# A change to a kernel

A Trainium2 kernel in raw Bass. Each change is traced through the code before it is run; then its result is given, and at the end why.

## The inputs

From the reference program:

~~~python
D_MODEL = 1024
BATCH = 1
SEQ = 128
DEPTH = 2
DEC_BATCH = 1
DEC_SEQ = 256
PAST_LEN = 128
GRID_W = 64
HA = 4
DHA = 64
A_W = HA * 2 * DHA
POOL_WINDOWS = (2, 4, 8, 16)
POOL_G = 4
POOL_GC = 128
POOL_W = POOL_G * POOL_GC
HC = 8
KVC = 2
REPC = HC // KVC
DHC = 64
WINDOW = 128
C_W = HC * DHC
N_BRANCH = 3
BRANCH_W = 512
QBLK = 128
SPLITS = (A_W, A_W, A_W, POOL_W, C_W, KVC * DHC, KVC * DHC)
IN_W = sum(SPLITS)
ROPE_BASE = 10000.0
ROT_HALF = 32
D_FF = 2816
N_EXP = 8
TOP_K = 2
D_FF_E = 1408
N_DENSE = (DEPTH + 1) // 2
N_MOE = DEPTH // 2
EPS = 1e-6
NEG_INF = -1e30
kernel_name = "hybrid_diffusion_prefix_step"
F32 = jnp.float32
_drawn_inputs = setup_inputs
def setup_inputs(seed: int = 0) -> dict:
    key = jax.random.key(seed)
    ks = iter(jax.random.split(key, 40))
    def nrm(shape, scale=1.0):
        return jax.random.normal(next(ks), shape, F32) * scale
    def gain(shape):
        return 1.0 + nrm(shape, 0.05)
    D = D_MODEL
    return {
        "x_prompt": nrm((BATCH, SEQ, D)),
        "x_sample": nrm((DEC_BATCH, DEC_SEQ, D)),
        "cache_diff_k": nrm((DEC_BATCH, DEPTH, PAST_LEN, HA, 2, DHA)),
        "cache_diff_v": nrm((DEC_BATCH, DEPTH, PAST_LEN, HA, 2 * DHA)),
        "cache_win_k": nrm((DEC_BATCH, DEPTH, PAST_LEN, KVC, DHC)),
        "cache_win_v": nrm((DEC_BATCH, DEPTH, PAST_LEN, KVC, DHC)),
        "c": nrm((DEC_BATCH, D)),
        "c_ctx": nrm((D,)),
        "w_ada": nrm((DEPTH, D, 6 * D), 0.5 * D ** -0.5),
        "b_ada": nrm((DEPTH, 6 * D), 0.01),
        "norm1_g": gain((DEPTH, D)),
        "norm2_g": gain((DEPTH, D)),
        "w_in": nrm((DEPTH, D, IN_W), D ** -0.5),
        "w_gate": nrm((DEPTH, D, N_BRANCH * D), D ** -0.5),
        "lam_p": nrm((DEPTH, 4, DHA), 0.1),
        "subln_g": gain((DEPTH, 2 * DHA)),
        "w_pool": nrm((DEPTH, POOL_G, POOL_GC, POOL_GC), POOL_GC ** -0.5),
        "pool_scale": gain((DEPTH, POOL_W)),
        "sink": nrm((DEPTH, HC), 0.5),
        "w_branch": nrm((DEPTH, N_BRANCH, BRANCH_W, D), BRANCH_W ** -0.5),
        "w_out": nrm((DEPTH, D, D), D ** -0.5),
        "w_ff_gate": nrm((N_DENSE, D, D_FF), D ** -0.5),
        "w_ff_up": nrm((N_DENSE, D, D_FF), D ** -0.5),
        "w_ff_down": nrm((N_DENSE, D_FF, D), D_FF ** -0.5),
        "w_router": nrm((N_MOE, D, N_EXP), D ** -0.5),
        "w_ex_gate": nrm((N_MOE, N_EXP, D, D_FF_E), D ** -0.5),
        "w_ex_up": nrm((N_MOE, N_EXP, D, D_FF_E), D ** -0.5),
        "w_ex_down": nrm((N_MOE, N_EXP, D_FF_E, D), D_FF_E ** -0.5),
        "final_g": gain((D,)),
    }
def setup_inputs(seed=0):
    import zlib
    import numpy as np
    out = dict(_drawn_inputs(seed))
    spreads = {}
    factors = {'cache_win_k': 3.122,
     'cache_win_v': 3.073,
     'b_ada': 2.898,
     'subln_g': 4.454,
     'pool_scale': 4.079,
     'sink': 22.681,
     'norm2_g': 2.674}
    for name, (base, spread) in spreads.items():
        noise = np.random.default_rng([zlib.crc32(name.encode()), seed]).standard_normal(out[name].shape)
        drawn = base * np.exp(spread * noise) if base else spread * noise
        out[name] = __import__('jax').numpy.asarray(drawn.astype(out[name].dtype))
    for name, factor in factors.items():
        out[name] = (out[name] * factor).astype(out[name].dtype)
    return out
~~~

## The kernel

This version passes the check below. Parts that the changes do not touch are left out, as marked.

~~~python
import math
from contextlib import ExitStack
import numpy as np
import concourse.bass as bass
from concourse import mybir
F32 = mybir.dt.float32
F32R = mybir.dt.float32r
ALU = mybir.AluOpType
ACT = mybir.ActivationFunctionType
X = mybir.AxisListType.X
P = 128
D = 1024
KD = D // P
DEPTH = 2
BLK = 3
T = BLK * P
GRID_W = 64
HA, DHA = 4, 64
HC, KVC, DHC = 8, 2, 64
# ... lines 20 to 23 left out
IN_W = 3 * A_COLS + 512 + HC * DHC + 2 * KVC * DHC
# ... lines 25 to 32 left out
N_WIN = IN_W // 256
# ... lines 34 to 39 left out
CHUNKS = (512, 512, 384)
# ... lines 41 to 49 left out
assert ADA_AT[-1] == DEPTH * N_ADA // 2 and ADA_AT[4] % RING == 0 == sum(ADA_SLOTS[4:]) % RING
UNITS_AT = [ADA_AT[4] + N_MIX, ADA_AT[6] + 2 * N_MIX + N_HALF * UNIT]
BASE = (ADA_AT[2], UNITS_AT[0] + N_HALF * UNIT)
EARLY = ADA_SLOTS[0] - RING
ADA_STEPS = {2: tuple(range(10)), 3: tuple(range(10)), 4: (1, 3, 5, 7, 9, 10), 5: (1, 3, 5, 7, 9)}
# ... lines 55 to 64 stand in the diff
    ident = np.eye(P, dtype=np.float32)
    pool = np.zeros((P, 4, T + 2 * P), np.float32)
    def mean_minus_self(n, w):
        m = np.zeros((n, n), np.float32)
        for t in range(n):
            lo, hi = max(t - w // 2, 0), min(t + w - w // 2, n)
            m[lo:hi, t] = np.float32(1.0) / np.float32(hi - lo)
# ... lines 72 to 91 left out
    before = (q[:, None] < q[None, :]).astype(np.float32)
    slots = np.broadcast_to(np.arange(P, dtype=np.float32), (P, P))
# ... lines 94 to 100 left out
def prefix_step_kernel(nc, a, outs, const):
    y_prompt, y_sample, new_dk, new_dv, new_wk, new_wv = outs
    ctx = ExitStack()
    with ctx:
        top = [(nc.sbuf_base + 31) // 32 * 32]
        sb_end = nc.sbuf_base + nc.sbuf_bytes_remaining
        def at(name, cols, offset, dt=F32, shape=None):
            return nc.alloc_sbuf_tensor_at(name, [P] + list(shape or [cols]), dt, offset=offset)
        def place(name, shape, dt=F32):
            n = int(np.prod(shape)) * 4
            t = nc.alloc_sbuf_tensor_at(name, [P] + list(shape), dt, offset=top[0])
            top[0] += (n + 31) // 32 * 32
            return t
        def sem(name):
            return ctx.enter_context(nc.semaphore(name))
# ... lines 116 to 123 left out
        hhi = place("hhi", [KD, T], F32R)
        hlo_at = top[0]
        hlo = place("hlo", [KD, T], F32R)
# ... lines 127 to 130 left out
        oraw_at = top[0]
# ... lines 132 to 167 left out
        vtok = place("vtok", [BLK, 640])
        utok_at = top[0]
        utok = place("utok", [BLK, 512])
        qTA = place("qTA", [4, T])
# ... lines 172 to 178 stand in the diff
        pooled = at("pooled", 4 * T, utok_at, shape=[4, T])
        ebuf = at("ebuf", 4 * T, utok_at, shape=[2, 2, T])
        osq = at("osq", 4 * T, gbuf_at, shape=[4, T])
        ctxk = at("ctxk", 768, gbuf_at, shape=[768])
        kcd = at("kcd", 768, gbuf_at + 3072, shape=[BLK, 256])
        vrows = at("vrows", 2 * P, gbuf_at, shape=[DEPTH, P])
        lamrow = at("lamrow", 512, gbuf_at + 1024, shape=[DEPTH * 2, 2, DHA])
        lamprod = at("lamprod", 256, gbuf_at + 3072, shape=[DEPTH * 2, DHA])
# ... lines 187 to 210 left out
        NQ = MAX_TASKS + 2
# ... lines 212 to 216 left out
        tk = at("tk", 6 * NQ, tk_at, shape=[6, NQ])
        rowx_at = tk_at + (24 * NQ + 31) // 32 * 32
        rowx = at("rowx", 2 * BLK * N_EXP, rowx_at, shape=[2, BLK, N_EXP])
        assert rowx_at + 8 * BLK * N_EXP <= oraw_at
# ... lines 221 to 227 stand in the diff
        mask = cst[:, C_MASK:C_ROPE].rearrange("p (i k) -> p i k", i=2)
        rope = cst[:, C_ROPE:C_TRI].rearrange("p (b c i) -> p b c i", b=2, c=2)
        tri = cst[:, C_TRI:C_POOL]
        ps = ctx.enter_context(nc.psum_tensor("ps", [P, 8, 512], F32))
# ... lines 232 to 234 left out
        hi_done, lo_done, mm_done = sem("hi_done"), sem("lo_done"), sem("mm_done")
# ... lines 236 to 242 left out
        sil_zeroed, silc_ready, pick_ready = sem("sil_zeroed"), sem("silc_ready"), sem("pick_ready")
        sqs_done, mod_done = sem("sqs_done"), sem("mod_done")
# ... lines 245 to 250 stand in the diff
        s_done, nmax_done, e_done, p_done = sem("s_done"), sem("nmax_done"), sem("e_done"), sem("p_done")
        tp_done, pt_evac, pv_done, o_evac = sem("tp_done"), sem("pt_evac"), sem("pv_done"), sem("o_evac")
# ... lines 253 to 281 left out
        def gate_slot(l, o, half, j):
            return BASE[l] + N_WIN + 6 * o + 3 * half + j + sum(ADA_SLOTS[2 * l + 2:2 * l + 2 + min(o, 2)])
# ... lines 284 to 294 left out
        def win_slot(l, s):
            return BASE[l] + s - (l == 0 and s < 3)
# ... lines 297 to 299 left out
        def ada_raw(n):
            if n < RING or n >= ADA_SLOTS[0]:
                return raw[:, n % RING, :]
            n -= RING
# ... lines 304 to 320 stand in the diff
            else:
                eng.wait_ge(raw_in[n % RING], more + 32 * raw_turn(n))
        block = ctx.enter_context(nc.Block())
        @block.sync
        def _(sp):
            def halves(n, dst, src, axis_cols=None):
                prior = n - RING if n >= ADA_SLOTS[0] + RING else n % RING if n >= ADA_SLOTS[0] else -1
                if prior in of_ada:
                    sp.wait_ge(mm_done, prior + 1)
                elif prior >= 0:
                    sp.wait_ge(lo_done, split_count(prior + 1))
                for i in range(2):
                    sp.dma_start(dst[i], src[i]).then_inc(early_in[n - RING] if RING <= n < ADA_SLOTS[0] else
                                                          raw_in[n % RING], 16)
            def k_by_cols(n, w, k, c0, width):
# ... lines 336 to 341 stand in the diff
                    d = raw[:, j, :].rearrange("p (w k c) -> p w k c", w=2, k=KD)
# ... lines 343 to 349 left out
                for dst, src in pieces:
                    sp.dma_start(dst, src).then_inc(raw_in[j], 16)
            def modulation(phase):
                for i in range(ADA_SLOTS[phase]):
                    l, c = divmod(ADA_AT[phase] + i, N_ADA // 2)
                    k_by_cols(ada_slot(phase, i), a["w_ada"][l], KD, 256 * c, 256)
# ... lines 356 to 359 left out
            for l in range(DEPTH):
# ... lines 361 to 367 stand in the diff
                    for half in range(2):
                        for j in range(2):
                            k_by_cols(gate_slot(l, o, half, j), a["w_gate"][l], KD,
                                      br * D + 512 * half + 256 * j, 256)
                        k_by_cols(branch_slot(l, o, half), a["w_branch"][l, br], 4, 512 * half, 512)
                for j in range(4):
                    k_by_cols(out_slot(l, j), a["w_out"][l], KD, 256 * j, 256)
                if l == 0:
                    n0 = UNITS_AT[l]
                    with sp.Fori(0, N_HALF) as u:
# ... lines 378 to 380 left out
                        for s in range(UNIT):
                            sp.wait_ge(lo_done, u * UNIT + split_count(n0 + s - RING + 1))
# ... lines 383 to 388 left out
            def expert_slot(w, s):
                j = s % MRAW
                if s < E_GU:
                    c, which, kh = s // 4, s % 4 // 2, s % 2
                    d = mraw[j][:, 0:E_USED[s]].rearrange("p (k c) -> p k c", k=4)
                    src = w[which][:, 4 * kh:4 * kh + 4, 512 * c:512 * c + CHUNKS[c]]
                else:
# ... lines 396 to 399 left out
                    src = w[2][:, f[0]:f[-1] + 1, :]
                sp.dma_start(d, src).then_inc(mraw_in[j], 16)
            for s in range(MRAW):
                if s < RING:
                    sp.wait_ge(lo_done, split_count(n0 + s - RING + 1))
                if s == RING:
                    sp.wait_ge(o_ready, 3 * DEPTH)
# ... lines 407 to 409 left out
            with sp.Fori(0, last) as q:
                w, after = [expert(sp.value_load(tasks[0:1, bass.ds(i, 1)], min_val=0, max_val=N_EXP - 1))
                            for i in (q, q + 1)]
                for s in range(MRAW, E_UNIT + MRAW):
                    sp.wait_ge(lo_done, q * E_UNIT + split_count(n0 + s - MRAW + 1))
                    expert_slot(w if s < E_UNIT else after, s % E_UNIT)
            w = expert(sp.value_load(tasks[0:1, bass.ds(last, 1)], min_val=0, max_val=N_EXP - 1))
            for s in range(MRAW, E_UNIT):
                sp.wait_ge(lo_done, last * E_UNIT + split_count(n0 + s - MRAW + 1))
# ... lines 419 to 494 left out
        def _(pe):
            def mm3(out, s, m, first, last, **kw):
                pe.matmul(out, s[0], m[0], start=first, stop=False, **kw)
                pe.matmul(out, s[0], m[1], start=False, stop=False, **kw)
                return pe.matmul(out, s[1], m[0], start=False, stop=last, **kw)
            def slot(n, k):
                return [w[:, n % RING, :].rearrange("p (k c) -> p k c", k=k) for w in (whi, wlo)]
            def ada_product(phase, i):
# ... lines 503 to 509 left out
                mm.then_inc(mm_done, 1)
            def ada_end(phase):
                n = 2 * ADA_SLOTS[phase]
                pe.wait_ge(ada_row, phase + 1)
                for c in range(2):
                    mm = pe.matmul(ps[:, 7, 256 + 32 * c:256 + 32 * c + n], adarow[:, c * P:(c + 1) * P], pick[:, 0:n],
                                   start=True, stop=True)
                mm.then_inc(ada_turned, 1)
# ... lines 518 to 538 left out
            def residual_turned(b):
                if b == 0:
                    pe.wait_ge(res_done, 16)
                for k in range(KD):
                    mm = pe.transpose(ps[:, 2 * b + k // 4, (k % 4) * P:(k % 4 + 1) * P],
# ... lines 544 to 594 stand in the diff
                pe.wait_ge(poolm_in, 16 * (l + 1))
                pe.wait_ge(tr_evac, N_TR * (l + 1))
                for g in range(4):
                    u = [utok[:, b, g * P:(g + 1) * P] for b in range(BLK)]
# ... lines 599 to 683 left out
            def wide(l, n, w, x):
# ... lines 685 to 698 left out
                mm.then_inc(mm_done, 1)
            def branch(l, o):
                for half in range(2):
                    i = 6 * l + 2 * o + half
                    for j in range(2):
                        n = gate_slot(l, o, half, j)
                        pe.wait_ge(lo_done, split_count(n + 1))
# ... lines 706 to 712 stand in the diff
                    n = branch_slot(l, o, half)
                    pe.wait_ge(lo_done, split_count(n + 1))
# ... lines 715 to 728 left out
                    mm.then_inc(mm_done, 1)
            def out_projection(l):
# ... lines 731 to 733 left out
                for half in range(2):
                    pe.wait_ge(merged_ready, 2 * l + half + 1)
                    for n in first:
                        if half == 0:
                            pe.wait_ge(lo_done, split_count(n + 1))
                        w = slot(n, KD)
                        for j in range(2):
# ... lines 741 to 743 left out
                            if half:
                                mm.then_inc((half_done, mm_done)[j], 1)
                for j in range(2, 4):
                    n = out_slot(l, j)
                    if l == 1 and j == 2:
                        pe.wait_ge(merge_done, 6 * DEPTH)
# ... lines 750 to 752 left out
                    pe.wait_ge(lo_done, split_count(n + 1))
# ... lines 754 to 931 left out
        def _(act):
            copy = ACT.Copy
            def hi(n):
                if n in of_ada:
                    return
                raw_wait(act, n)
                if n >= RING:
                    act.wait_ge(mm_done, n - RING + 1)
                act.activation(whi[:, n % RING, :], raw[:, n % RING, :], copy).then_inc(hi_done, 1)
            def ada_rows(phase):
                act.wait_ge(mm_done, ada_slot(phase, ADA_SLOTS[phase] - 1) + 1)
                act.activation(adarow[:, :], ps[:, 7, 0:256], copy).then_inc(ada_row, 1)
            def ada_end(phase):
                a0, a1 = ADA_AT[phase], ADA_AT[phase + 1]
                dst = turned[:, :, :, :].rearrange("p l n v -> p (l n v)")[:, 4 * a0:4 * a1]
                act.wait_ge(ada_turned, phase + 1)
                act.activation(dst.rearrange("p (i c v) -> p c i v", c=2, v=2),
                               ps[:, 7, 256:320].rearrange("p (c i v) -> p c i v", c=2, v=2)[:, :, 0:a1 - a0, :], copy
                               ).then_inc(ada_read, 1)
            def square(m0, m1):
                act.activation(macc[:, m0:m1, :], xT[:, m0:m1, :], ACT.Square).then_inc(sq_done, 1)
            def root(i):
                act.wait_ge(ssq_done, i + 1)
                act.activation(rcol[:, 0, :], ps[:, 4:4 + BLK, 0], ACT.Sqrt, scale=1.0 / D, bias=epsc[:, 0:1]).then_inc(rms_done, 1)
            def residual_turned(b):
                act.wait_ge(x2_tr, b + 1)
                act.activation(xtok2[:, b, :], ps[:, 2 * b:2 * b + 2, :].rearrange("p a c -> p (a c)"), copy).then_inc(x2_ev, 1)
            def modulate(i):
                l, which = i // 2, i % 2
                sh = (SH1, SH2)[which]
                for p in range(4):
# ... lines 963 to 967 left out
                    for v, t in ((0, slice(P, T)), (1, slice(0, P))):
                        act.activation(macc[:, k, t], macc[:, k, t], ACT.Identity,
                                       scale=amul[:, l, which, k, v:v + 1],
# ... lines 971 to 973 left out
                    if i < 3:
# ... lines 975 to 1022 stand in the diff
                act.activation(pooled[:, :, :], ps[:, 4:8, 0:T], copy).then_inc(pool_ev, 1)
            def pool_out(l):
                act.wait_ge(pooly_mm, l + 1)
                for g in range(4):
                    x = act.activation(oraw[:, g, :], ps[:, 4 + g, 0:T], copy, scale=cols[:, l, R_PS + g:R_PS + g + 1])
                    x.then_inc(chain_p, 1)
                act.wait_ge(chain_p, 4 * (l + 1))
                act.activation(ohi[:, :, :], oraw[:, :, :], copy).then_inc(oh_done, 1)
            def attention(l, kind):
# ... lines 1032 to 1043 left out
                def pt_copy(i):
# ... lines 1045 to 1049 left out
                    act.activation(pt[:, n % 2, 0:nk], ps[:, 4 + n % 2, 0:nk], copy).then_inc(pt_evac, 1)
                def o_copy(h):
# ... lines 1052 to 1058 stand in the diff
                exps(0)
                for t in range(12):
                    if t + 1 < 12:
                        exps(t + 1)
                    if t >= 10 and kind == 0:
                        hi(gate_slot(l, kind + 1, 0, t - 10))
# ... lines 1065 to 1075 left out
                if kind == 0:
                    act.activation(osq[:, :, :], oraw[:, :, :], ACT.Square).then_inc(osq_done, 1)
                    act.wait_ge(oss_done, l + 1)
                    act.activation(osq[:, 3, :], ps[:, 4, 0:T], ACT.Sqrt, scale=1.0 / P, bias=epsc[:, 0:1]).then_inc(orms_done, 1)
                else:
                    o_high(l, kind)
            def o_high(l, kind):
                if kind == 0:
                    act.wait_ge(on_done, l + 1)
                act.wait_ge(mm_done, branch_slot(l, kind, 1) + 1)
                act.activation(ohi[:, :, :], oraw[:, :, :], copy).then_inc(oh_done, 1)
            def gate_out(l, o, half, j):
                n = gate_slot(l, o, half, j)
                act.wait_ge(mm_done, n + 1)
# ... lines 1090 to 1092 left out
                act.activation(gbuf[:, 2 * j:2 * j + 2, :], pair(gate_pair(l, n)), ACT.Tanh, scale=0.5).then_inc(gate_evac, 1)
            def units():
                n0 = UNITS_AT[0]
                with act.Fori(0, N_HALF) as u:
                    def unit_hi(s):
                        act.wait_ge(raw_in[s % RING], u * (32 * UNIT // RING) + 32 * raw_turn(n0 + s))
                        act.wait_ge(mm_done, u * UNIT + (n0 + s - RING + 1))
                        used = len(DOWN[s - GU]) * D if GU <= s < UNIT else SLOT
                        act.activation(whi[:, s % RING, 0:used], raw[:, s % RING, 0:used], copy).then_inc(hi_done, 1)
                    for s in range(UNIT):
                        unit_hi(s + 2)
                        if s < GU:
                            act.wait_ge(mm_done, u * UNIT + (n0 + s + 1))
# ... lines 1106 to 1122 left out
            def expert_task(q, more):
# ... lines 1124 to 1141 left out
                act.activation(ysb[:, 0:512], ps[:, 4, :], copy).then_inc(ya_ev, 1)
            def experts():
                act.activation(fin[:, 1, 0:1], epsc[:, :], copy).then_inc(ya_ev, 1)
# ... lines 1145 to 1160 left out
            for r, src in ((R_BADA, a["b_ada"]), (R_N1, a["norm1_g"]), (R_N2, a["norm2_g"]), (R_PS, a["pool_scale"]),
                           (R_SUB, a["subln_g"])):
                n = src.shape[1] // P
                act.dma_start(vrows[r:r + n, :, :], src.rearrange("l (r c) -> r l c", c=P)).then_inc(init_in, 16)
            for r, src in ((R_C, a["c"][0]), (R_CTX, a["c_ctx"]), (R_FIN, a["final_g"])):
                n = src.shape[0] // P
                act.dma_start(vrows[r:r + n, 0, :], src.rearrange("(r c) -> r c", c=P)).then_inc(init_in, 16)
# ... lines 1168 to 1174 left out
            act.activation(cols[:, 0, :], ps[:, 6, 0:R_END], copy).then_inc(v_ev, 1)
            act.activation(cols[:, 1, 0:R_C], ps[:, 6, P:P + R_C], copy).then_inc(v_ev, 1)
# ... lines 1177 to 1182 left out
            for b in range(BLK):
                act.wait_ge(x_tr, b + 1)
                act.activation(xT[:, :, b * P:(b + 1) * P],
                               ps[:, 2 * b:2 * b + 2, :].rearrange("p a (k t) -> p (a k) t", t=P), copy).then_inc(x_ev, 1)
# ... lines 1187 to 1191 left out
            ada_end(0)
            hi(win_slot(0, 0))
            act.wait_ge(mods_ready, 1)
            for l in range(DEPTH):
                b0 = BASE[l]
# ... lines 1197 to 1214 stand in the diff
                    if o:
                        attention(l, o - 1)
                    for half in range(2):
                        for j in range(2):
                            n = gate_slot(l, o, half, j)
                            hi(n + 2)
# ... lines 1221 to 1226 left out
                for half in range(2):
                    k = slice(4 * half, 4 * half + 4)
                    act.wait_ge(mm_done, gate_slot(l, 2, 1, 1) + 1)
                    act.wait_ge(merge_done, 6 * l + 5 + half)
                    act.activation(hhi[:, k, :], macc[:, k, :], copy, scale=0.5).then_inc(mh_done, 1)
                for j in range(4):
                    if l == 1 and j == 2:
                        act.wait_ge(g2_tr, 1)
                        act.activation(adarow[0:KD, :], ps[0:KD, 7, 0:2 * P], copy).then_inc(g2_ready, 1)
# ... lines 1236 to 1249 left out
                else:
                    act.wait_ge(rt_rows, 1)
                    act.activation(lrow[:, :], ps[:, 7, 0:T], copy).then_inc(lrow_ready, 1)
                    for b in range(BLK):
                        act.wait_ge(h2_tr, b + 1)
                        act.activation(h2tok[:, b, :], ps[:, 2 * b:2 * b + 2, :].rearrange("p a c -> p (a c)"), copy
                                       ).then_inc(h2_ev, 1)
# ... lines 1257 to 1263 stand in the diff
            def link(ins):
                count[0] += 1
                ins.then_inc(chain_v, 1)
                dve.wait_ge(chain_v, count[0])
            def lo(n):
                if n in of_ada:
                    return
                dve.wait_ge(hi_done, split_count(n + 1))
                dve.tensor_tensor(wlo[:, n % RING, :], raw[:, n % RING, :], whi[:, n % RING, :].bitcast(F32),
                                  ALU.subtract).then_inc(lo_done, 1)
# ... lines 1274 to 1295 left out
            def h_low(i, p):
                k = slice(2 * p, 2 * p + 2)
                dve.wait_ge(hf_done, 4 * i + p + 1)
                dve.tensor_tensor(hlo[:, k, :], macc[:, k, :], hhi[:, k, :].bitcast(F32), ALU.subtract).then_inc(h_ready, 1)
# ... lines 1300 to 1310 left out
            def modulations(l, c0, c1, norms, read):
                dve.wait_ge(ada_read, read)
                b = cols[:, l, R_BADA + c0:R_BADA + c1].unsqueeze(2).to_broadcast([P, c1 - c0, 2])
                m = mods[:, l, c0:c1]
                link(dve.tensor_tensor(m, turned[:, l, c0:c1, :], b, ALU.add))
# ... lines 1316 to 1318 left out
                    link(dve.tensor_tensor(amul[:, l, which], amul[:, l, which],
                                           cols[:, l, g:g + KD].unsqueeze(2).to_broadcast([P, KD, 2]), ALU.mult))
# ... lines 1321 to 1331 stand in the diff
                              for i in range(2))
                    a1, a2 = x[:, :, :, 0, :], x[:, :, :, 1, :]
                    dve.tensor_tensor(t1, a2, si, ALU.mult)
                    link(dve.tensor_tensor(t2, a1, si, ALU.mult))
                    dve.tensor_tensor(a1, a1, co, ALU.mult)
# ... lines 1337 to 1349 stand in the diff
                            if g == 1 and i == 1:
                                x.then_inc(rope_done, 1)
# ... lines 1352 to 1399 left out
            def merge(l, o, half):
                dve.wait_ge(mm_done, branch_slot(l, o, half) + 1)
                dve.wait_ge(gate_evac, 12 * l + 4 * o + 2 * half + 2)
                dst = macc[:, 4 * half:4 * half + 4, :]
                if o == 0:
                    dve.scalar_tensor_tensor(dst, gbuf[:, :, :], 1.0, ps[:, 4:8, 0:T], ALU.add, ALU.mult).then_inc(merge_done, 1)
# ... lines 1406 to 1426 left out
            def router():
# ... lines 1428 to 1459 left out
                index = slotc[:, P:P + NQ].unsqueeze(2).to_broadcast([P, NQ, 8])
# ... lines 1461 to 1576 left out
            def units():
                n0 = UNITS_AT[0]
                with dve.Fori(0, N_HALF) as u:
                    def unit_lo(s):
                        used = len(DOWN[s - GU]) * D if GU <= s < UNIT else SLOT
                        dve.wait_ge(hi_done, u * UNIT + split_count(n0 + s + 1))
                        dve.tensor_tensor(wlo[:, s % RING, 0:used], raw[:, s % RING, 0:used],
                                          whi[:, s % RING, 0:used].bitcast(F32), ALU.subtract).then_inc(lo_done, 1)
# ... lines 1585 to 1595 left out
                    for m in range(KD):
                        if m < KD - 1:
                            dve.wait_ge(down_m, u * (KD - 1) + (m + 1))
                        else:
                            dve.wait_ge(mm_done, u * UNIT + (n0 + UNIT))
# ... lines 1601 to 1613 left out
            dve.memset(rope_t[:, :, :], 0.0).then_inc(unit_done, 8)
# ... lines 1615 to 1619 left out
            dve.tensor_reduce(pick[:, :], ident.rearrange("p (j v) -> p v j", v=32), X, ALU.add).then_inc(pick_ready, 1)
# ... lines 1621 to 1628 left out
            dve.wait_ge(lam_done, DEPTH)
# ... lines 1630 to 1636 left out
            lo(win_slot(0, 0))
            for l in range(DEPTH):
                b0 = BASE[l]
# ... lines 1640 to 1649 stand in the diff
                    if o == 2:
                        o_low(l, o)
                    for half in range(2):
                        for j in range(2):
                            lo(gate_slot(l, o, half, j) + 2)
# ... lines 1655 to 1690 left out
def kernel(**inputs):
# ... lines 1692 to 1702 left out
    outs = [nc.dram_tensor(f"out_{i}_dram", s, F32, kind="ExternalOutput").ap() for i, s in enumerate(_OUTS)]
# ... lines 1704 to 1706 left out
~~~

## The check

Each version is built for the chip and then run in the instruction-level simulator with its race detector on. The run must end, and the outputs must be finite and agree with the reference within bounds. A version can fail by a data race, a semaphore race, a deadlock, NaN or inf, wrong values, a read of memory that it has not written, or a refusal by the build. The simulator fills memory that was never written with NaN and refuses most reads of bytes that still belong to an earlier tile.

## Change 1, to the kernel above

~~~diff
--- before.py
+++ after.py
@@ -55,10 +55,12 @@
 assert all(2 + len(ADA_STEPS[p]) == ADA_SLOTS[p] <= 16 for p in ADA_STEPS)
 SQS = (1, 2, 2 + N_HALF, 3 + N_HALF)
 SQ0 = (0, 5, 5 + 5 * N_HALF, 10 + 5 * N_HALF)
-WIN = (0, 1, 2, 3, 8, 9, 10, 4, 5, 6, 7)
-N_ROT = 7
-WIN_INC = N_WIN + 1
-N_TR = N_ROT + 1
+PROJ = ((0, 512), (512, 512), (2048, 512), (2560, 256), (1024, 512), (1536, 512))
+Q_A, K_A, Q_C, KV_C, V_A, U_B = range(len(PROJ))
+PROJ_SLOTS = ((0, 1), (2, 3), (4, 5), (6,), (7, 8), (9, 10))
+N_ROT = 4
+WIN_INC = 3 * len(PROJ) - 1
+N_TR = 8
 R_BADA, R_N1, R_N2, R_PS, R_SUB, R_C, R_CTX, R_FIN, R_END = 0, 48, 56, 64, 68, 69, 77, 85, 93
 SH1, SC1, G1, SH2, SC2, G2 = (8 * i for i in range(6))
 def shape_constants():
@@ -172,7 +174,7 @@
         kTA = place("kTA", [4, 512])
         qTC = place("qTC", [4, T])
         kTC = place("kTC", [2, 512])
-        stage = place("stage", [2, BLK, 256])
+        stage = place("stage", [BLK, 512])
         ctxv = place("ctxv", [640])
         assert top[0] <= sb_end, (top[0], sb_end)
         pt = at("pt", 2 * T, stage_off := top[0] - 2560 - 2 * BLK * 256 * 4, shape=[2, T])
@@ -221,7 +223,7 @@
         assert 5632 + 8 * KF * P <= 3 * 4 * 4 * T and 4 * SLOT * (MRAW - RING) + 12 * D <= top[0] - shared
         ssum = at("ssum", 2 * T, olo_at, shape=[2, T])
         rcmp = at("rcmp", 2 * BLK * 64, gbuf_at, shape=[2, BLK, 64])
-        rope_t = at("rope_t", 256, oraw_at, shape=[2, 128])
+        rope_t = at("rope_t", 512, oraw_at, shape=[2, 256])
         assert top[0] <= sb_end, (top[0], sb_end)
         assert shared + 2 * KF * T * 4 + 6144 <= sb_end
         ident = cst[:, 0:P]
@@ -245,6 +247,7 @@
         sq_done, ssq_done, xn_done, hf_done = sem("sq_done"), sem("ssq_done"), sem("xn_done"), sem("hf_done")
         h_ready = sem("h_ready")
         win_evac, rope_done, tr_done, tr_evac = sem("win_evac"), sem("rope_done"), sem("tr_done"), sem("tr_evac")
+        proj_block = sem("proj_block")
         layer_in = [sem(f"layer_in{l}") for l in range(DEPTH)]
         poolm_in, kv_out = sem("poolm_in"), sem("kv_out")
         pool_mm, pool_ev, pooly_mm = sem("pool_mm"), sem("pool_ev"), sem("pooly_mm")
@@ -304,17 +307,18 @@
             return early_hi[:, n, :] if n < RING else early_lo[:, n - RING, :]
         def split_count(n):
             return n - sum(x < n for x in of_ada)
-        def win_turn(l, i):
-            return WIN_INC * l + i + 1 + (i >= 6)
+        def evac_turn(l, u, b):
+            return WIN_INC * l + 3 * u + b + 1 - (u > KV_C)
+        def block_turn(l, u, b):
+            return 2 * (len(PROJ) - 1) * l + 2 * (u - (u > KV_C)) + b + 1
         def gate_pair(l, n):
-            return (n - gate_slot(l, 0, 0, 0) + 1) % 2
-        def win_out(s, b=None):
-            if s < 2:
-                out = ps[:, 3 * s:3 * s + 3, 0:256]
-            else:
-                out = ps[:, 2 * (s % 2):2 * (s % 2) + 2, :].rearrange("p a c -> p (a c)")[:, 0:BLK * 256].rearrange(
-                    "p (b c) -> p b c", b=BLK)
-            return out if b is None else out[:, b, :]
+            return (n - gate_slot(l, 0, 0, 0)) % 2
+        def proj_out(u):
+            return ps[:, 3 * (u % 2):3 * (u % 2) + 3, 0:PROJ[u][1]]
+        def turned_banks(ti):
+            if ti % 2 == 0:
+                return (0, 1) if ti in (0, 4) else (3, 4)
+            return (2, 6) if ti in (1, 5) else (5, 6)
         def raw_wait(eng, n, more=0):
             if RING <= n < ADA_SLOTS[0]:
                 eng.wait_ge(early_in[n - RING], 32)
@@ -336,6 +340,13 @@
                 d = ada_raw(n)[:, 0:k * width].rearrange("p (k c) -> p k c", k=k)
                 s = w.rearrange("(k p) c -> p k c", p=P)[:, :, c0:c0 + width]
                 halves(n, [d[:, 0:k // 2], d[:, k // 2:k]], [s[:, 0:k // 2], s[:, k // 2:k]])
+            def projection_slot(l, s):
+                u = [s in x for x in PROJ_SLOTS].index(True)
+                c0, width = PROJ[u]
+                if u == KV_C:
+                    k_by_cols(win_slot(l, s), a["w_in"][l], KD, c0, width)
+                else:
+                    k_by_cols(win_slot(l, s), a["w_in"][l, 512 * PROJ_SLOTS[u].index(s):][0:512], 4, c0, width)
             def unit_slot(w, s):
                 j = s % RING
                 if s < GU:
@@ -361,7 +372,7 @@
                 for s in range(N_WIN):
                     if l == 0 and s == 3:
                         modulation(1)
-                    k_by_cols(win_slot(l, s), a["w_in"][l], KD, 256 * WIN[s], 256)
+                    projection_slot(l, s)
                 for o, br in enumerate(ORDER):
                     if o:
                         modulation(2 * l + o + 1)
@@ -544,51 +555,62 @@
                                       xT[:, k, b * P:(b + 1) * P], ident)
                 mm.then_inc(x2_tr, 1)
             def rot_transposes(l, ti):
-                r = N_TR * l + ti
-                pe.wait_ge(rope_done, N_ROT * l + ti + 1)
-                if r >= 1:
-                    pe.wait_ge(tr_evac, r)
-                for c in range(2):
+                pe.wait_ge(rope_done, N_ROT * l + ti // 2 + 1)
+                if ti % 2 and (l or ti > 1):
+                    pe.wait_ge(tr_evac, N_TR * l + ti - 1)
+                for c, bank in enumerate(turned_banks(ti)):
                     for b in range(BLK):
-                        src = kcd[:, b, c * P:(c + 1) * P] if ti == 6 else stage[:, ti % 2, b, c * P:(c + 1) * P]
-                        mm = pe.transpose(ps[:, 4 + c, b * P:(b + 1) * P], src, ident)
+                        x = 256 * (ti % 2) + c * P
+                        src = kcd[:, b, c * P:(c + 1) * P] if ti == 6 else stage[:, b, x:x + P]
+                        mm = pe.transpose(ps[:, bank, b * P:(b + 1) * P], src, ident)
                 mm.then_inc(tr_done, 1)
             def input_projection(l):
-                def window(s, ks):
-                    n = win_slot(l, s)
-                    w = slot(n, KD)
-                    for b in range(BLK):
-                        for k in ks:
-                            mm = mm3(win_out(s, b), [h[:, k, b * P:(b + 1) * P] for h in (hhi, hlo)],
-                                     [x[:, k, :] for x in w], k == 0, k == KD - 1)
-                    if KD - 1 in ks:
-                        mm.then_inc(mm_done, 1)
+                def products(u, b, ks):
+                    s = PROJ_SLOTS[u][ks[0] // 4 if len(PROJ_SLOTS[u]) == 2 else 0]
+                    w = slot(win_slot(l, s), 4 if len(PROJ_SLOTS[u]) == 2 else KD)
+                    for k in ks:
+                        kw = k % 4 if len(PROJ_SLOTS[u]) == 2 else k
+                        mm = mm3(proj_out(u)[:, b, :], [h[:, k, b * P:(b + 1) * P] for h in (hhi, hlo)],
+                                 [x[:, kw, :] for x in w], k == 0, k == KD - 1)
+                    return mm
                 for p in range(4):
                     pe.wait_ge(h_ready, 8 * l + p + 1)
-                    for s in range(2):
-                        if p == 0:
-                            pe.wait_ge(lo_done, split_count(win_slot(l, s) + 1))
-                        window(s, (2 * p, 2 * p + 1))
-                for s in range(2, N_WIN):
-                    pe.wait_ge(lo_done, split_count(win_slot(l, s) + 1))
-                    pe.wait_ge(win_evac, win_turn(l, s - 2))
-                    window(s, range(KD))
-                    if s == 2:
-                        pe.wait_ge(win_evac, WIN_INC * l + 2)
-                        rot_transposes(l, 0)
-                        if l == 0:
+                    if p % 2 == 0:
+                        pe.wait_ge(lo_done, split_count(win_slot(l, p // 2) + 1))
+                    for b in range(BLK):
+                        mm = products(Q_A, b, (2 * p, 2 * p + 1))
+                        if p == 3 and b < 2:
+                            mm.then_inc(proj_block, 1)
+                    if p % 2:
+                        mm.then_inc(mm_done, 1)
+                for u in range(1, len(PROJ)):
+                    if u > 1:
+                        pe.wait_ge(win_evac, evac_turn(l, u - 2, 2) if u - 2 != KV_C else evac_turn(l, KV_C, 1))
+                        pe.wait_ge(tr_evac, N_TR * l + (2 * (u - 1) if u < U_B else N_TR))
+                    for i, s in enumerate(PROJ_SLOTS[u]):
+                        pe.wait_ge(lo_done, split_count(win_slot(l, s) + 1))
+                        for b in range(BLK):
+                            mm = products(u, b, range(4 * i, 4 * i + 4) if u != KV_C else range(KD))
+                            if b == BLK - 1:
+                                mm.then_inc(mm_done, 1)
+                            elif i == 1:
+                                mm.then_inc(proj_block, 1)
+                            if i == 0 and b and u <= V_A:
+                                ti = 2 * (u - 1) + b - 1
+                                if ti < N_TR - 1:
+                                    rot_transposes(l, ti)
+                                else:
+                                    context_transposes(l)
+                        if l == 0 and s == 2:
                             ada_product(1, 0)
-                    if s == 3 and l == 0:
-                        ada_end(1)
-                    if s <= N_ROT:
-                        rot_transposes(l, s - 1)
-                    if s == N_ROT + 2:
-                        context_transposes(l)
+                        if l == 0 and s == 3:
+                            ada_end(1)
             def context_transposes(l):
                 pe.wait_ge(layer_in[l], 16 * 8)
-                pe.wait_ge(tr_evac, N_TR * l + 7)
+                pe.wait_ge(tr_evac, N_TR * l + 6)
                 for c in range(6):
-                    mm = pe.transpose(ps[:, 4 + c // 4, (c % 4) * P:(c % 4 + 1) * P], ctxk[:, c * P:(c + 1) * P], ident)
+                    mm = pe.transpose(ps[:, turned_banks(7)[c // 4], (c % 4) * P:(c % 4 + 1) * P],
+                                      ctxk[:, c * P:(c + 1) * P], ident)
                 mm.then_inc(tr_done, 1)
             def pool_sums(l):
                 pe.wait_ge(win_evac, WIN_INC * (l + 1))
@@ -706,7 +728,7 @@
                         if i and j == 0:
                             pe.wait_ge(gate_evac, 2 * i)
                         if o == half == 0:
-                            pe.wait_ge(win_evac, win_turn(l, 9 + j))
+                            pe.wait_ge(win_evac, evac_turn(l, V_A, 2) if j == 0 else evac_turn(l, U_B, 0))
                         if o and half == 0 and j == 0:
                             pe.wait_ge(e_done, 24 * l + 12 * o)
                         wide(l, n, slot(n, KD), (hhi, hlo))
@@ -975,48 +997,54 @@
                         act.activation(hhi[:, k:k + 2, :], macc[:, k:k + 2, :], copy).then_inc(hf_done, 1)
                     if i == p == 0:
                         hi(win_slot(0, 1))
-            def input_evac(l, i):
-                act.wait_ge(mm_done, win_slot(l, i) + 1)
-                src, s = win_out(i), WIN[i]
-                if i < N_ROT:
-                    if i >= 2:
-                        act.wait_ge(tr_done, N_TR * l + i - 1)
-                    if i == 4:
-                        act.wait_ge(kv_out, 16 * (6 * l + 2))
-                    if i == 0 and l:
-                        act.wait_ge(kv_out, 16 * 6 * l)
-                    act.activation(stage[:, i % 2], src, copy).then_inc(win_evac, 1)
-                    if s == 10:
-                        act.activation(vtok[:, :, 512:640], src[:, :, P:256], copy).then_inc(win_evac, 1)
-                elif s < 6:
-                    act.activation(vtok[:, :, (s - 4) * 256:(s - 3) * 256], src, copy).then_inc(win_evac, 1)
-                else:
-                    act.activation(utok[:, :, (s - 6) * 256:(s - 5) * 256], src, copy).then_inc(win_evac, 1)
-                if s in (2, 3, 4, 5, 10):
-                    act.wait_ge(win_evac, win_turn(l, i))
-                if s in (2, 3):
-                    act.dma_start(new_dk[0, l].rearrange("t h m d -> t (h m d)")[:, (s - 2) * 256:(s - 1) * 256],
-                                  stage[:, i % 2, 0, :]).then_inc(kv_out, 16)
-                if s in (4, 5):
-                    act.dma_start(new_dv[0, l].rearrange("t h e -> t (h e)")[:, (s - 4) * 256:(s - 3) * 256],
-                                  vtok[:, 0, (s - 4) * 256:(s - 3) * 256]).then_inc(kv_out, 16)
-                if s == 10:
-                    act.dma_start(new_wk[0, l].rearrange("t g d -> t (g d)"), stage[:, 0, 0, 0:P]).then_inc(kv_out, 16)
+            def input_evac(l, u):
+                out = proj_out(u)
+                if u <= KV_C and u:
+                    act.wait_ge(tr_done, N_TR * l + 2 * u)
+                if u == Q_A and l:
+                    act.wait_ge(kv_out, 16 * 4 * l)
+                if u == Q_C:
+                    act.wait_ge(kv_out, 16 * (4 * l + 1))
+                for b in range(BLK):
+                    if u == KV_C or b == BLK - 1:
+                        act.wait_ge(mm_done, win_slot(l, PROJ_SLOTS[u][-1]) + 1)
+                    else:
+                        act.wait_ge(proj_block, block_turn(l, u, b))
+                    if u == KV_C:
+                        act.activation(stage[:, :, 0:P], out[:, :, 0:P], copy).then_inc(win_evac, 1)
+                        act.activation(vtok[:, :, 512:640], out[:, :, P:256], copy).then_inc(win_evac, 1)
+                        break
+                    dst = vtok[:, b, 0:512] if u == V_A else utok[:, b, :] if u == U_B else stage[:, b, :]
+                    act.activation(dst, out[:, b, :], copy).then_inc(win_evac, 1)
+                if u == K_A:
+                    act.wait_ge(win_evac, evac_turn(l, K_A, 0))
+                    act.dma_start(new_dk[0, l].rearrange("t h m d -> t (h m d)"), stage[:, 0, :]).then_inc(kv_out, 16)
+                if u == KV_C:
+                    act.wait_ge(win_evac, evac_turn(l, KV_C, 1))
+                    act.dma_start(new_wk[0, l].rearrange("t g d -> t (g d)"), stage[:, 0, 0:P]).then_inc(kv_out, 16)
                     act.dma_start(new_wv[0, l].rearrange("t g d -> t (g d)"), vtok[:, 0, 512:640]).then_inc(kv_out, 16)
+                if u == V_A:
+                    act.wait_ge(win_evac, evac_turn(l, V_A, 0))
+                    act.dma_start(new_dv[0, l].rearrange("t h e -> t (h e)"), vtok[:, 0, 0:512]).then_inc(kv_out, 16)
             def turned_evac(l, ti):
                 act.wait_ge(tr_done, N_TR * l + ti + 1)
-                src = ps[:, 4:6, 0:T]
-                if ti < 2:
-                    act.activation(qTA[:, 2 * ti:2 * ti + 2, :], src, copy, scale=DHA ** -0.5).then_inc(tr_evac, 1)
+                b0, b1 = turned_banks(ti)
+                src = ps[:, b0:b0 + 2, 0:T]
+                if b1 > b0 + 1:
+                    dst, scale = (qTA, DHA ** -0.5) if ti == 1 else (qTC, DHC ** -0.5)
+                    act.activation(dst[:, 2, :], ps[:, b0, 0:T], copy, scale=scale)
+                    act.activation(dst[:, 3, :], ps[:, b1, 0:T], copy, scale=scale).then_inc(tr_evac, 1)
+                elif ti == 0:
+                    act.activation(qTA[:, 0:2, :], src, copy, scale=DHA ** -0.5).then_inc(tr_evac, 1)
                 elif ti < 4:
                     act.activation(kTA[:, 2 * ti - 4:2 * ti - 2, 0:T], src, copy).then_inc(tr_evac, 1)
                 elif ti < 6:
-                    act.activation(qTC[:, 2 * ti - 8:2 * ti - 6, :], src, copy, scale=DHC ** -0.5).then_inc(tr_evac, 1)
+                    act.activation(qTC[:, 0:2, :], src, copy, scale=DHC ** -0.5).then_inc(tr_evac, 1)
                 elif ti == 6:
                     act.activation(kTC[:, :, 0:T], src, copy).then_inc(tr_evac, 1)
                 else:
-                    act.activation(kTA[:, :, T:512], ps[:, 4, :].rearrange("p (h c) -> p h c", h=4), copy)
-                    act.activation(kTC[:, :, T:512], ps[:, 5, 0:256].rearrange("p (h c) -> p h c", h=2),
+                    act.activation(kTA[:, :, T:512], ps[:, b0, :].rearrange("p (h c) -> p h c", h=4), copy)
+                    act.activation(kTC[:, :, T:512], ps[:, b1, 0:256].rearrange("p (h c) -> p h c", h=2),
                                    copy).then_inc(tr_evac, 1)
             def pool_copy(l):
                 act.wait_ge(pool_mm, l + 1)
@@ -1052,7 +1080,7 @@
                     act.wait_ge(pv_done, it0 + 3 * per * (h + 1))
                     act.activation(oraw[:, h, :], ps[:, 6, 0:T], copy).then_inc(o_evac, 1)
                 if kind == 0:
-                    act.wait_ge(kv_out, 16 * 6 * (l + 1))
+                    act.wait_ge(kv_out, 16 * 4 * (l + 1))
                     act.wait_ge(o_ready, 3 * l + 1)
                 else:
                     act.wait_ge(o_ready, 3 * l + 2)
@@ -1197,18 +1225,23 @@
                 if l:
                     root(2 * l)
                 modulate(2 * l)
-                for s in range(N_WIN):
-                    hi(win_slot(l, s + 2))
-                    input_evac(l, s)
-                    if s == 2:
-                        turned_evac(l, 0)
-                    if 2 <= s <= N_ROT:
-                        turned_evac(l, s - 1)
-                    if s == N_ROT + 2:
-                        turned_evac(l, 7)
-                    if l == 0 and s == 2:
+                for u, slots in enumerate(PROJ_SLOTS):
+                    late = l == 0 and u == K_A
+                    if not late:
+                        hi(win_slot(l, slots[0] + 2))
+                    if 1 <= u <= V_A:
+                        for ti in (2 * u - 2, 2 * u - 1):
+                            turned_evac(l, ti)
+                    if late:
+                        hi(win_slot(l, slots[0] + 2))
                         ada_rows(1)
-                    if l == 0 and s == 3:
+                    if l == 0 and u == Q_A:
+                        input_evac(l, u)
+                    if len(slots) == 2:
+                        hi(win_slot(l, slots[1] + 2))
+                    if l or u:
+                        input_evac(l, u)
+                    if late:
                         ada_end(1)
                 pool_copy(l)
                 for o in range(3):
@@ -1257,7 +1290,7 @@
                     act.wait_ge(h2_ev, BLK)
                     act.dma_start(h2d.rearrange("(b p) d -> p b d", p=P), h2tok[:, :, :]).then_inc(h2_out, 16)
                     experts()
-            act.wait_ge(kv_out, 16 * 6 * DEPTH)
+            act.wait_ge(kv_out, 16 * 4 * DEPTH)
         @block.vector
         def _(dve):
             count = [0]
@@ -1321,11 +1354,11 @@
                 if 0 in norms:
                     lam_init = 0.8 - 0.6 * math.exp(-0.3 * l)
                     link(dve.tensor_scalar(subg[:, l:l + 1], cols[:, l, R_SUB:R_SUB + 1], 1.0 - lam_init, None, ALU.mult))
-            def rotate(l, ti):
-                dve.wait_ge(win_evac, win_turn(l, ti))
-                heads = 2 if ti == 6 else 4
+            def rotate(l, u):
+                heads = 2 if u == KV_C else 8
                 for b in range(2):
-                    x = stage[:, ti % 2, b + 1, 0:heads * 64].rearrange("p (h s f i) -> p h s f i", h=heads, s=2, f=2)
+                    dve.wait_ge(win_evac, evac_turn(l, u, 0 if u == KV_C else b + 1))
+                    x = stage[:, b + 1, 0:heads * 64].rearrange("p (h s f i) -> p h s f i", h=heads, s=2, f=2)
                     co, si = (rope[:, b, c, :].rearrange("p (s i) -> p s i", s=2).unsqueeze(1)
                               .to_broadcast([P, heads, 2, 16]) for c in range(2))
                     t1, t2 = (rope_t[:, i, 0:heads * 32].rearrange("p (h s i) -> p h s i", h=heads, s=2)
@@ -1337,13 +1370,13 @@
                     link(dve.tensor_tensor(a2, a2, co, ALU.mult))
                     dve.tensor_tensor(a1, a1, t1, ALU.subtract)
                     x = dve.tensor_tensor(a2, a2, t2, ALU.add)
-                    if b == 0 or ti == 6:
+                    if b == 0 or u == KV_C:
                         link(x)
                     else:
                         x.then_inc(rope_done, 1)
-                        dve.wait_ge(rope_done, N_ROT * l + ti + 1)
-                if ti == 6:
-                    src = stage[:, ti % 2, :, 0:P]
+                        dve.wait_ge(rope_done, N_ROT * l + u + 1)
+                if u == KV_C:
+                    src = stage[:, :, 0:P]
                     for g in range(2):
                         for i in range(2):
                             x = dve.tensor_copy(kcd[:, :, g * P + i * 64:g * P + i * 64 + 64], src[:, :, g * 64:g * 64 + 64])
@@ -1640,10 +1673,14 @@
                 if l:
                     reciprocal_root(2 * l)
                 normalise(2 * l, l > 0)
-                for s in range(N_WIN):
-                    lo(win_slot(l, s + 2))
-                    if s < N_ROT:
-                        rotate(l, s)
+                for u, slots in enumerate(PROJ_SLOTS):
+                    lo(win_slot(l, slots[0] + 2))
+                    if l == 0 and u == Q_A:
+                        rotate(l, u)
+                    if len(slots) == 2:
+                        lo(win_slot(l, slots[1] + 2))
+                    if u < N_ROT and (l or u):
+                        rotate(l, u)
                 for o in range(3):
                     if o:
                         attention(l, o - 1)
~~~

### Trace

1. Hunks in order.
 - Constants: WIN goes; PROJ, PROJ_SLOTS, N_ROT=4, WIN_INC=17, N_TR=8 come.
 - `stage` [2,3,256] becomes [3,512]: same 6144 bytes.
 - `rope_t` [2,128] becomes [2,256] at oraw_at: 2048 bytes.
 - New semaphore `proj_block`.
 - Helpers evac_turn, block_turn, gate_pair (parity flipped), proj_out, turned_banks.
 - SP: `projection_slot`, row-halved weights.
 - PE: rot_transposes, input_projection, context_transposes, the gate's win_evac waits.
 - ACT: input_evac, turned_evac, kv_out counts 6 to 4 per layer, loop order.
 - DVE: rotate by unit, loop order.

2. Counts of win_evac. Units 0,1,2 give 3 each (1..9), KV_C gives 2 (10,11), V_A 12..14, U_B 15..17. evac_turn(l,3,1)=9+1+1=11; evac_turn(l,4,0)=12+0+1-1=12; (5,2)=15+2+1-1=17=WIN_INC. All increments come from ACT in queue order, so the counts agree.

3. proj_block: two per unit except KV_C. block_turn(u=0)=1,2; u=1: 3,4; u=2: 5,6; u=4: 2*3+1=7,8; u=5: 9,10; layer step 10. In PE, u=0 increments at p==3, b<2. For u>0, `elif i == 1` on b=0,1; for KV_C i=0 only, so none. Matches. mm_done: slot 0 after p=1, slot 1 after p=3, later slots at b==2. The old code also gave one per slot. For layer 0, slot 2, ada_product(1,0) follows, then ada_end(1) after s==3; the old order had ada_product after s=2 and ada_end after s=3, so mm_done order stays.

4. Weights: u=Q_A slot 0 loads rows 0..511, columns 0..511, viewed k=4, width 512: `k_by_cols(..., 4, c0, width)`, as w_branch does. Slice `[512*index:][0:512]` on an AP gives 512 rows. products: ks[0]//4 selects the slot, kw=k%4, columns 0:512. For Q_A p=0 ks=(0,1), slot 0; p=2 ks=(4,5), slot 1. KV_C: `range(KD)`, slot(…,KD) width 256. SLOT is 2048 columns either way. Column map: w_in order is q 0, k 512, v 1024, u 1536, qc 2048, kc 2560, vc 2688. PROJ agrees.

5. Does slot 0 finish at mm_done before it is complete? p=1 ends k=3, slot 0 done. Correct. A matmul output is 512 fp32, one bank; start on k==0 clears just that bank's own block. Q_A blocks occupy banks 0,1,2, each one group, interleaved across banks only. Old u<2 sat two windows in banks 0..5 likewise.

6. Banks: even u uses 0,1,2; odd u 3,4,5. turned_banks: ti 0:(0,1), 1:(2,6), 2:(3,4), 3:(5,6), 4:(0,1), 5:(2,6), 6:(3,4), 7:(5,6). During u=1 (banks 3-5) transposes 0,1 write 0,1,2 (unit 0's banks, evacuated) and 6. Waited by rope_done 1, which follows DVE's win_evac waits for b=1,2 only on blocks 1,2; in-order ACT makes evac 3 imply all. Rope_done 1 needs win_evac 3, so banks 0-2 are read. Bank 7 holds ada work (columns 0:256 and 256 up), bank 6 was used by the initial vrow transposes and SSQ uses 4..6 (`ps[:,4:4+BLK,0]`). Root's read of bank 6 precedes h_ready. Bank 3-5 in unit 1 start: SSQ banks 4,5 read by root before modulate, before h_ready. Closed for both layers.

7. PE u=2 waits win_evac evac_turn(0,2)=3 and tr_evac N_TR*l+2: turned 0,1 left banks 0,1,2. u=3: win_evac 6, tr_evac 4. u=4: evac_turn(2,2)=9, tr_evac 6. u=5: evac_turn(3,1)=11, tr_evac 8 (ti 6,7). Unit 5 uses banks 3,4,5; ti 6,7 used 3,4,5,6. Good. Transposes: for u=1, ti=0,1; u=2 ti 2,3; u=3 ti 4,5; u=4 ti 6 and context at 7. In u=3, i=0, b=1,2: fine.

8. rot_transposes waits: even ti has no tr_evac wait; its banks are the previous unit's, free by rope_done. Odd ti waits tr_evac 8l+ti-1 for bank 6: ti=3 waits 2, so ti=1 is evacuated. ti=5 waits 4. ti=1,l=1 waits 8. context waits 6. Bank 6, layer 0 ti=1: skipped, closed by step 6. For l=1 ti=1, bank 6's later users (attention o_copy, root) finish ahead of h_ready. ti=0, l=1, bank 0: unit 0 itself wrote it.

9. rope_done: ti//2+1 with ti=6 gives 4 = KV_C. The printed tail `if g == 1 and i == 1: x.then_inc(rope_done, 1)` raises it for unit 3; units 0-2 from the else branch. kcd written by unit 3 copies; ctxk in gbuf at 0..3071, kcd at +3072, 3072 bytes: unchanged.

10. stage reuse. ACT input_evac(u=1 to 3) waits tr_done 8l+2u: u=1 waits 2, i.e. ti 0,1 done reading. K rows out of stage[:,0,:] by DMA: Q_C waits kv_out 16*(4l+1). Is that the only increment then? Per layer: dk, wk, wv, dv. At Q_C only dk of this layer can be outstanding, earlier ones all waited (`16*4*l` at Q_A). Good. wk from stage: next layer waits 4l. Rotation alters rows b+1 only, so block 0 is untouched while the DMA reads it; `kTC`/kcd only read stage. DVE's rotate waits win_evac for the unit's own block, so ACT has written it.

11. KV_C: stage[:,:,0:128] evac overwrites Q_C's, tr_done 6 covers. `rotate` unit 3 waits evac_turn(3,0)=10. Its act wait for wk: evac 11. Fine. pt aliases stage region: stage_off = top-2560-6144, the start of stage; attention kind 0 waits kv_out 16*4*(l+1) and o_ready.

12. Deadlock: DVE, l=0: lo(slot 2), rotate Q_A, lo(slot 3). lo(2) needs hi(2). ACT l=0,u=0: hi(slot0+2), input_evac Q_A, hi(slot 3). Hi(2) at ring: needs mm_done n-RING+1; RING is not printed, though hi(n+2) ran two slots ahead in the old order, suggesting RING is at least 2. Then hi(2) needs at most slot 0 done at p=1, which PE reaches without evac. Layer 0, K_A: slots[0]=2 is late: ACT does turned_evac 0,1 before hi(slot 4), needing tr_done 1,2; PE's transposes ti 0,1 sit inside u=1,i=0, slot 2, with lo(2) already done and rotate 0 done. Good. Then hi(4) needs slot 2 mm_done; then ada_rows(1) needs ada_product after slot 2: fine. hi(slot 5) needs at most slot 3 mm_done: PE's ada_product waits possibly ada data only; slot 3's lo was issued. ada_end(1) on PE waits ada_row from ACT, given earlier. input_evac K_A then needs block turns, tr_done 2: satisfied. ACT ada_end(1) last.

13. Layer 1, u=0: ACT hi(2), hi(3), then evac. hi(3) needs at most slot 1 done, p=3. DVE lo(2), lo(3), rotate. PE u=1 i=0 needs lo(2), b=1 needs rope 1: fine. u=1: ACT hi(4) needs at most mm_done slot 2, reached after ti 0,1, which need no ACT beyond tr_evac 8l for ti=1. Then turned_evac. u=2 on PE: slot 4 needs lo(4): DVE lo(4) at u=1 first, hi(4) ahead. hi(5) ahead of evac 1 needs at most slot 3. u=3 (one slot 6): hi(slot 8) needs at most slot 6 complete, which includes ti 4,5. PE ti 4 needs rope_done for unit 2, DVE rotate(2) after lo(6),lo(7): hi(6),hi(7) at ACT u=2, hi(7) needs at most slot 5 done. No cycle. u=4: hi(9) needs at most slot 7 done, containing ti 6 and context; ti 6 needs rotate 3, DVE after lo(8), ACT hi(8) earlier. Good. u=5: hi(11), hi(12) are gate slots.

14. rope_t reach: [2,256] from 1024 to 2048 bytes over oraw. The initial `dve.memset(rope_t...)` names the whole tile. Is oraw live then? oraw is attention/pool output; layer 1's rotate follows layer 0's branch. tk/rowx are kept below oraw_at. Within rotate, t1/t2 for heads=8 use 256 columns. Between successive blocks b, `link(x)` waits. Between u's, rope_done wait. Operand dims: P,h,s,i: four dims, as before.

15. Gate: gate_pair flipped. Slot j=0 uses pair 0 and j=1 pair 1, or per `pair`, whose definition is unprinted. j=0 waits V_A fully evacuated (banks 0-2), j=1 waits evac_turn(5,0)=15, only U_B block 0, bank 3. If pair 0 is banks 0,1 and pair 1 banks 2,3, exactly these are freed. The old parity with last window s=10 (banks 0,1) put j=0 on pair 1, matching banks 2,3 of window 9: consistent. The pool uses banks 4-7: pool_sums waits WIN_INC*(l+1)=17 and tr_evac N_TR, so 4,5,6 are free. Later gate_pair alternation keeps its period; n even steps include branch and ada slots, 3 per half: alternation shifts equally on both engines.

16. turned_evac with split banks: `b1 > b0+1` for (2,6) only; (5,6) is adjacent. ti=1 goes to qTA 2,3; ti=5 to qTC. The first activation has no increment, but ACT completes in FIFO order, the second's increment covers it; the printed context branch uses the same two-copy form with the skill page giving strict FIFO for ScalarE.

17. Forecast: counts, banks and buffer reuse all agree. The riskiest new access is the gate's j=1 write into bank 3 after only U_B block 0's evacuation, closed by evac_turn(l,U_B,0)=15 and the pair layout; `pair` itself is unprinted but the old waits fit it. A pass is expected.

Verdict before the run: it passes the check (chance of passing: 77 in 100).

### Result

The version failed with a data race.

~~~text
PsumBankConflict: PSUM bank conflict (core 0): PE WRITE(ps) and the earlier Activation READ(ps) both use PSUM bank 3, partitions 0-31, and nothing orders them: the earlier instruction is Activation instruction #68 and engine PE is only synchronized with Activation instructions through #67.
Prior Instruction I-7439 : ACT Activation out=[dt.float32@vtok_93_set+512:[[1920, 128], [640, 3], [1, 128]]] in=[dt.float32@ps_set+1664:[[4096, 128], [512, 3], [1, 128]], 0, 1, 0] func=ActivationFunctionType.Copy  update:S[win_evac]++1
Current Instruction I-1609 :  PE Matmult wait:S[rope_done]>=4 out=[dt.float32@ps_set+1536:[[4096, 128], [1, 128]]] in=[dt.float32@cst_64_set:[[576, 128], [1, 128]], dt.float32@kcd_106_set:[[768, 128], [1, 128]]] start_tensor_calc=True stop_tensor_calc=True is_transpose=True tile_size=(128, 128) tile_position=(0, 0) 
~~~

## Trying a fix

The message puts Activation #68, the copy from `ps` offset 1664 (bank 3, column 128) to `vtok` columns 512:640, against the PE transpose of `kcd` into offset 1536, bank 3, column 0. `rope_done>=4` makes it layer 0, `ti == 6`. `proj_out(KV_C)` is banks 3 to 5, and `input_evac` reads them twice: the `stage` copy raises `win_evac` to 10, the `vtok` copy to 11. `rotate` waits only for 10, `evac_turn(l, KV_C, 0)`, so `rope_done` 4 does not cover the second read. The change set this off through `turned_banks(6) = (3, 4)`; the old code always turned into banks 4 and 5. PE must have count 11 before `ti == 6`. A wait there leaves the rotation free, and also covers bank 5 for the later context transposes. Units 0 to 2 rotate after their last block's evacuation, so they lack the slip.

~~~diff
--- before.py
+++ after.py
@@ -557,4 +557,6 @@
             def rot_transposes(l, ti):
                 pe.wait_ge(rope_done, N_ROT * l + ti // 2 + 1)
+                if ti == 6:
+                    pe.wait_ge(win_evac, evac_turn(l, KV_C, 1))
                 if ti % 2 and (l or ti > 1):
                     pe.wait_ge(tr_evac, N_TR * l + ti - 1)
~~~

PE now holds `win_evac` 17 * l + 11 before it writes banks 3 and 4, so both reads of `KV_C` are over. No cycle arises: the second copy follows the first in the ACT queue and needs only slot 6 and `tr_done` 6, both earlier. Later `win_evac` increments come after the counted ones. The remaining risk is another conflict hidden behind this one, chiefly the flipped `gate_pair` against the left-out attention and `pair` lines. Chance of passing: 80 in 100.

The patched version passed the check.

The run confirms that the wait closes the reported conflict and that no deadlock or further fault shows; the patched version was not run on a chip. It cures the fault, holding PE only where bank 3 is still read and keeping the change's new banks. `rotate` could wait for 11 instead. "Units 0 to 2 rotate after their last block's evacuation" is false: `b + 1` starts at block 1; `rope_done` follows block 2's.

## Why change 1 failed

The rule that decides the case, from the Trainium skill's PSUM page, goes by bank and quadrant. The first transpose writes columns 0:128 of its bank, which the second copy does not read; the next (b = 1) writes columns 128:256, the very ones it reads. Before the change, KV_C's window went through banks 0 and 1, apart from the transposes, and `rotate` waited for `win_turn(l, 6)`, which counts both copies of that window. So `turned_banks(6)` is only half of what set the fault off: the change also lowered the wait of `rotate` to the first copy.

A chip would be harmed if the accesses overlapped: that page measured PSUM_COLLISION and wrong read data for a TensorE write against a ScalarE read. How often they overlap on a chip was not run.

The trace in hindsight. Step 8 went wrong. Step 6 had checked `rope_done` for Q_A alone and rightly found win_evac 3; step 8 then said of every even `ti` "its banks are the previous unit's, free by rope_done". That holds for units 0 to 2, where `rotate` waits block b+1, and the last wait is block 2's. For KV_C `rotate` waits index 0, and step 11 printed it, "unit 3 waits evac_turn(3,0)=10", next to "evac 11", without asking which copy 11 is or who still reads banks 3 to 5. Putting 10 beside the two increments of step 2 (10, 11) and `turned_banks(6)` = (3, 4) shows the gap.

Step 7's waits are right but bind u=5 at 11, after ti 6 has already run inside u=4; the patched version asks for 11 at ti 6 itself. Step 17's "counts, banks and buffer reuse all agree" inherits the error. Step 13 is also wrong that slot 2's `mm_done` comes after ti 1, slot 6's after ti 5 and slot 7's after the context transposes: at b = 2 the product carries the increment, and the transposes come behind it. The waits on `mm_done` therefore need less than it says, and its finding of no cycle there is not weakened.

To carry over. When one PSUM bank is drained by several copies, check that the wait ahead of the next writer, traced through any intermediate engine, counts the last copy, for each unit separately and not only for the first.
